# A change to a kernel

A Trainium2 kernel in Tile for eight cores. Each change is traced through the code before it is run; then its result is given, and at the end why.

## The inputs

From the reference program:

~~~python
D_MODEL = 1024
BATCH = 1
SEQ = 256
DEPTH = 2
CTX_LEN = 256
GRID_W = 64
GLA_HEADS = 4
GLA_DK = 64
GLA_DV = 128
GLA_KW = GLA_HEADS * GLA_DK
GLA_VW = GLA_HEADS * GLA_DV
DECAY_RANK = 16
GATE_NORMALIZER = 16.0
CHUNK = 64
CONV_CH = D_MODEL - GLA_VW
CONV_K = 3
MIX_W = GLA_VW + CONV_CH
PROJ_SIZES = (GLA_KW, GLA_KW, GLA_VW, GLA_VW, DECAY_RANK, DECAY_RANK, CONV_CH, CONV_CH, CONV_CH)
PROJ_W = sum(PROJ_SIZES)
D_FF = 2816
N_EXPERTS = 8
TOP_K = 2
D_FF_EXPERT = 3584
N_DENSE = (DEPTH + 1) // 2
N_MOE = DEPTH // 2
EPS = 1e-6
kernel_name = "hybrid_gla_shortconv_moe_dit"
_drawn_inputs = setup_float32
def setup_float32(seed: int = 0) -> dict:
    key = jax.random.key(0)
    ks = iter(jax.random.split(key, 32))
    nrm = lambda shape, scale: jax.random.normal(next(ks), shape, jnp.float32) * scale
    gain = lambda shape: 1.0 + nrm(shape, 0.02)
    d = D_MODEL
    return {
        "x": nrm((BATCH, SEQ, d), 1.0),
        "c": nrm((BATCH, d), 1.0),
        "ctx": nrm((BATCH, CTX_LEN, d), 1.0),
        "c_ctx": nrm((d,), 1.0),
        "w_mod": nrm((DEPTH, d, 6 * d), d ** -0.5),
        "b_mod": nrm((DEPTH, 6 * d), 0.02),
        "g_mix_pre": gain((DEPTH, d)),
        "g_mix_post": gain((DEPTH, d)),
        "w_in": nrm((DEPTH, d, PROJ_W), d ** -0.5),
        "w_decay": nrm((DEPTH, 2, DECAY_RANK, GLA_KW), DECAY_RANK ** -0.5),
        "b_decay": nrm((DEPTH, 2, GLA_KW), 0.5),
        "gla_norm": gain((DEPTH, GLA_DV)),
        "conv_w": nrm((DEPTH, CONV_K, CONV_CH), CONV_K ** -0.5),
        "w_out": nrm((DEPTH, MIX_W, d), MIX_W ** -0.5),
        "g_ffn_pre": gain((DEPTH, d)),
        "g_ffn_post": gain((DEPTH, d)),
        "w1": nrm((N_DENSE, d, D_FF), d ** -0.5),
        "w3": nrm((N_DENSE, d, D_FF), d ** -0.5),
        "w2": nrm((N_DENSE, D_FF, d), D_FF ** -0.5),
        "w_router": nrm((N_MOE, d, N_EXPERTS), d ** -0.5),
        "e_w1": nrm((N_MOE, N_EXPERTS, d, D_FF_EXPERT), d ** -0.5),
        "e_w3": nrm((N_MOE, N_EXPERTS, d, D_FF_EXPERT), d ** -0.5),
        "e_w2": nrm((N_MOE, N_EXPERTS, D_FF_EXPERT, d), D_FF_EXPERT ** -0.5),
    }
def setup_float32(seed=0):
    import zlib
    import numpy as np
    out = dict(_drawn_inputs(seed))
    spreads = {}
    factors = {'gla_norm': 4.047}
    for name, (base, spread) in spreads.items():
        noise = np.random.default_rng([zlib.crc32(name.encode()), seed]).standard_normal(out[name].shape)
        drawn = base * np.exp(spread * noise) if base else spread * noise
        out[name] = __import__('jax').numpy.asarray(drawn.astype(out[name].dtype))
    for name, factor in factors.items():
        out[name] = (out[name] * factor).astype(out[name].dtype)
    return out
def setup_inputs():
    return {k: jnp.asarray(v).astype(jnp.bfloat16) for k, v in setup_float32(0).items()}
~~~

## The kernel

This version passes the check below. Parts that the changes do not touch are left out, as marked.

~~~python
from contextlib import ExitStack
import ml_dtypes
import numpy as np
import concourse.bass as bass
from concourse import mybir
from concourse.kernels.custom_comms.mesh import (
    tile_mesh_allgather_device,
    tile_mesh_alltoall_device,
)
FP32 = mybir.dt.float32
BF = mybir.dt.bfloat16
I32 = mybir.dt.int32
# ... lines 13 to 16 left out
G8 = [list(range(8))]
SET6 = "natural_log_exp_and_others"
EPS = 1e-6
RB = 57344
# ... lines 21 to 32 left out
def _consts():
# ... lines 34 to 37 left out
    mask1 = np.ones((128, 2, 256))
# ... lines 39 to 47 left out
    cmb64 = (p[:, None] % 64 == p[None, :] % 64).astype(float)
    cmb32 = (p[:, None] % 32 == p[None, :] % 32).astype(float)
    iota = np.ascontiguousarray(np.broadcast_to(np.arange(256)[None, :], (128, 256)))
    f = (p < 64).astype(float)
    b = 1.0 - f
# ... lines 53 to 59 stand in the diff
        for q in range(16):
            k, sg_ = q // 2, q % 2
            if sg_ == (j % 64) // 32 and k // 4 == j // 64:
# ... lines 63 to 69 stand in the diff
    out = outs[0]
    ctx = ExitStack()
    with ctx:
# ... lines 73 to 84 left out
        P1 = ctx.enter_context(tc.sbuf_pool(name="persist", bufs=1))
        AR = ctx.enter_context(tc.sbuf_pool(name="arena", bufs=1))
        T1 = ctx.enter_context(ExitStack())
        T = T1.enter_context(tc.sbuf_pool(name="temps", bufs=1))
        PX = ctx.enter_context(ExitStack())
        PS = PX.enter_context(tc.psum_pool(name="ps", bufs=8))
        def ps(shape, dt=FP32, name="ps"):
            return PS.tile(shape, dt, name=name, tag="ps")
        def ar(shape, dt, off, name):
            return AR.tile(shape, dt, offset=off, name=name)
        def dep(inst, on, cls):
            tc.add_manual_dep(
                inst.ins, on.ins.name, mybir.DependencyInfo(cls, mybir.DependencyReason.DATA), reason="order"
            )
        Sync, NoSync = mybir.DependencyClass.Sync, mybir.DependencyClass.NoSync
        chain = []
        gates = []
# ... lines 102 to 111 left out
        xt = ar([128, 4, 1024], BF, RB + 12288, "xt")
        crow = P1.tile([28, 128], BF, name="crow")
        rows = T.tile([128, 128], BF, name="rows")
# ... lines 115 to 122 stand in the diff
        wmod0 = ar([128, 8, 768], BF, RB, "wmod0")
# ... lines 124 to 173 left out
        for nh in range(2):
# ... lines 175 to 185 left out
        wr = T.tile([128, 8, 8], BF, name="wr")
# ... lines 187 to 191 left out
        wout0 = load_wout(0, RB + 35328)
        fw13 = ar([128, 2, 8, 352], BF, RB + 55296, "fw13")
        wmod1 = ar([128, 8, 768], BF, 43008, "wmod1")
# ... lines 195 to 200 left out
        def load_layer0():
            load_fw13(1)
            for k in range(4):
                load(
# ... lines 205 to 210 stand in the diff
        load_fw13(0)
# ... lines 212 to 224 left out
        identb = cb[:, 0:128]
        onesb = cb[:, 128:256]
        ustrict = cb[:, 256:384]
        mask1 = cm[:, 0:512]
        mask2 = cm[:, 512:640].rearrange("p (g i) -> p g i", g=4)
# ... lines 230 to 235 stand in the diff
        cT = P1.tile([128, 28], FP32, name="cT")
# ... lines 237 to 246 left out
        sc = P1.tile([128, 4, 8], BF, name="sc")
        nc.vector.tensor_copy(sc[:, 0:2].rearrange("p s k -> p (s k)"), t_e[:])
# ... lines 249 to 268 stand in the diff
            return mods[:].rearrange("p r (j s) -> p (r j) s", s=2).rearrange("p (g k) s -> p g k s", g=6)
        def rstd(out_ap, ss, n):
            nc.scalar.activation(out_ap, ss, AF.Ln, scale=1.0 / n, bias=eps1)
            return nc.scalar.activation(out_ap, out_ap, AF.Exp, scale=-0.5)
# ... lines 273 to 275 left out
        def stats(s):
# ... lines 277 to 279 left out
            nc.vector.scalar_tensor_tensor(
                junk2[:], xt[:, 2 * s + 1, :], 1.0, xt[:, 2 * s + 1, :], ALU.mult, ALU.mult,
                accum_out=ss4[:, 2 * s + 1 : 2 * s + 2],
# ... lines 283 to 301 left out
        def evac_x(s, k):
# ... lines 303 to 305 left out
            else:
                nc.vector.tensor_scalar(
                    hT0[:, k, s, :], src, sc1[:, k, s : s + 1], sh1[:, k, s : s + 1], ALU.mult, ALU.add
                )
        stats(0)
# ... lines 311 to 317 stand in the diff
        nc.vector.tensor_copy(rowT[:], rt_ps[:])
# ... lines 319 to 333 left out
        def mixer(l, win, hS_w, hM_w, hM_r, early, window):
            bd = rowT[:, 84 + l : 85 + l]
            M_ps = ps([128, 2, 160])
            S_ps = ps([128, 2, 224])
            def proj_tok(p, hw, width):
                for t in range(2):
                    for i, k in enumerate(KORD):
                        nc.tensor.matmul(p[:, t, :], lhsT=hw(k, t), rhs=win[:, k, 0:width], start=(i == 0), stop=(i == 7))
            def proj(c0):
                p = ps([128, 256])
# ... lines 344 to 352 stand in the diff
                aT = T.tile([32, 256], BF, name=f"aT{s}")
# ... lines 354 to 360 stand in the diff
                if after is not None:
                    dep(i, after, NoSync)
                nc.scalar.activation(zt[:], zt[:], AF.Exp, scale=-1.0)
                return zt, nc.scalar.activation(zt[:], zt[:], AF.Ln, bias=1.0)
            def decay_sum(la, zt, s, after=None):
                i = nc.vector.tensor_tensor(la[:], la[:], zt[:], ALU.subtract)
                if after is not None:
                    dep(i, after, NoSync)
# ... lines 369 to 393 stand in the diff
            for i, w in enumerate((128, 64, 32)):
# ... lines 395 to 402 left out
            PB = PM.rearrange("p (b w) -> p b w", w=32)
# ... lines 404 to 415 stand in the diff
                n = e1 - e0
# ... lines 417 to 424 left out
            nc.scalar.activation(E[:, 2, :], D[:, 1, :], AF.Exp, scale=1.0 / 16)
            nc.scalar.activation(E[:, 3:5, :], D[:, 2:4, :], AF.Exp, scale=1.0 / 16)
# ... lines 427 to 436 stand in the diff
            vM = T.tile([128, 2, 128], BF, name="vM")
            nc.scalar.copy(vM[:], M_ps[:, :, 0:128])
            vS = T.tile([128, 2, 128], BF, name="vS")
            nc.scalar.copy(vS[:], S_ps[:, :, 0:128])
# ... lines 441 to 463 left out
                    blk(X1[r + w : r + 2 * w, jt, b0 : b0 + w], kb, li, 2 + li, b0 + w, b0 + 2 * w, b0, b0 + w)
# ... lines 465 to 472 stand in the diff
            Et_ps = ps([128, 2, 128], BF)
            for t in range(2):
                nc.tensor.transpose(Et_ps[:, t, :], EkS[:, 128 * t : 128 * t + 128], identb)
# ... lines 476 to 485 left out
            st = T.tile([128, 128], BF, name="st")
# ... lines 487 to 544 left out
        def row_source(srcs, after=None):
            n = len(srcs)
            tp = ps([16, 4, 128])
            for i, v in enumerate(srcs):
                nc.tensor.transpose(tp[:, i, :], v.rearrange("p k s -> p (k s)"), identf)
            rw = T.tile([16, 2, 4, 128], BF, name="rowsrc", tag="rowsrc")
            nc.scalar.copy(rw[:, 0, 0:n], tp[:, 0:n])
            i = nc.vector.tensor_tensor(rw[:, 1, 0:n], tp[:, 0:n], rw[:, 0, 0:n], ALU.subtract)
# ... lines 553 to 564 stand in the diff
                        )
                        dep(mm, pe, NoSync)
# ... lines 567 to 572 stand in the diff
            if plus1:
                nc.vector.scalar_tensor_tensor(t[:], mods[:, g], 1.0, gb, ALU.add, ALU.mult)
            else:
# ... lines 576 to 603 stand in the diff
            hw = width // halves
            for i in range(halves):
                sl_ = slice(hw * i, hw * i + hw)
                nc.vector.scalar_tensor_tensor(XS[:, sl_], t2[:, sl_], rr[:, 0:1], XS[:, sl_], ALU.mult, ALU.add)
# ... lines 608 to 629 stand in the diff
                        cc.remote_dma_broadcast_einops(
                            flat[q], owns[q][:].rearrange("p n b t -> p (n b t)"), remote_sem=cc.sems[q], repeat="R p f -> S p R f"
# ... lines 632 to 637 stand in the diff
            return b // 2, 2 * n + b % 2
        def silu_table(after):
            dep(nc.scalar.preload_act_table_set("silu_and_others"), after, NoSync)
        GG1 = T.tile([128, 512], FP32, name="GG1")
        SC2 = T.tile([128, 512], FP32, name="SC2")
        SH2 = T.tile([128, 512], FP32, name="SH2")
        GG2 = ar([128, 512], FP32, RB + 8192, "GG2")
        SC1b = ar([128, 512], FP32, RB + 10240, "SC1b")
        SH1b = ar([128, 512], FP32, RB + 51712, "SH1b")
        res = T.tile([128, 512], FP32, name="res")
        def early0():
# ... lines 649 to 655 stand in the diff
            win0,
            lambda k, t: hT0[:, k, 0, 128 * t : 128 * t + 128],
            lambda k, t: hT0[:, k, bass.ds(m_pe, 1), 128 * t : 128 * t + 128].rearrange("p a t -> p (a t)"),
            lambda k: hT0[:, k, bass.ds(m_pe, 1), :].rearrange("p a t -> p (a t)"),
            early0,
# ... lines 661 to 689 stand in the diff
        first = None
        for half in range(2):
            ks = [k for k in range(8) if pk(k)[0] == half]
            for f, fw in enumerate(FW):
                for w in range(2):
                    for i, k in enumerate(ks):
                        mm = nc.tensor.matmul(
# ... lines 697 to 702 left out
                        if half == 1:
                            first = first or mm
                if half == 1:
                    sl = T.tile([128, 512], FP32, name="sl", tag="w2", bufs=3)
                    last_silu = nc.scalar.activation(sl[:fw], fps[f, 0][:fw], AF.Silu)
                    nc.vector.tensor_tensor(ffu[:fw, f, :], fps[f, 1][:fw], sl[:fw], ALU.mult)
        mods1 = gather_mods(1, modown1)
        rw = row_source(
# ... lines 711 to 716 stand in the diff
        precv = ar([128, 8, 512], BF, RB + 28672, "precv")
        for s in range(8):
            p = ps([128, 512])
            for f, fw in enumerate((128, 128, 96)):
                for nh in range(2):
                    pe = nc.tensor.matmul(
# ... lines 723 to 727 left out
                        tile_position=(0, 64 * nh),
                    )
            if s % 2:
                act = nc.scalar.copy(psend[:, s, :], p[:])
            else:
# ... lines 733 to 749 stand in the diff
            nc.scalar.dma_start(
                out=xres[32 * dq : 32 * dq + 32, :], in_=res[64 * nh + 32 : 64 * nh + 64, 256 * half : 256 * half + 256]
# ... lines 752 to 754 left out
        for dst, lo in ((hM1, bass.ds(m_dve * 32, 32)), (hS1, slice(0, 32))):
# ... lines 756 to 764 left out
        wout1 = load_wout(1, RB + 57344)
        load_w2(0, 28672)
        load_w13(1, 0, 43008)
        GG1x, SC2x, SH2x = (T.tile([128, 512], FP32, name=n_)[:, 0:256] for n_ in ("GG1", "SC2", "SH2"))
        GG2x = P1.tile([128, 256], FP32, name="GG2x")
        rw = row_source(
            [
                combT(mods1, 4, gT(2, 1), True, "ct2")[:], combT(mods1, 2, gT(1, 1), False, "ct1")[:], mods1[:, 3],
# ... lines 773 to 782 stand in the diff
            return pre_
        Y, abt = [], []
        pre, mr1 = mixer(
# ... lines 786 to 790 left out
# ... lines 791 to 813 stand in the diff
        tpv = tp[:].rearrange("p b (n t) -> p b n t", n=4)
        HG = ar([128, 8, 8, 32], BF, RB, "HG")
        own = P1.tile([128, 4, 2, 32], BF, name="hown32")
        nc.vector.tensor_copy(own[:].rearrange("p n b t -> p b n t"), tpv)
        ownlo = P1.tile([128, 4, 2, 32], BF, name="hownlo")
# ... lines 819 to 832 stand in the diff
            cc.remote_dma_broadcast_einops(
                HGf, own[:].rearrange("p n b t -> p (n b t)"), remote_sem=cc.sems[0], repeat="R p f -> S p R f"
            )
# ... lines 836 to 842 stand in the diff
        T = ctx.enter_context(tc.sbuf_pool(name="moe", bufs=1, reuse_waits="tile"))
# ... lines 844 to 876 left out
        sel = T.tile([128, 2, 4], FP32, name="sel")
# ... lines 878 to 892 left out
        nc.vector.tensor_scalar(cnti[:, 1:3, :], cnt[:, 1:3, :], 1.0, None, ALU.add)
# ... lines 894 to 904 stand in the diff
        exi = nc.scalar.activation(dd[:], dd[:], AF.Exp)
        pre = nc.scalar.preload_act_table_set("silu_and_others")
        dep(pre, exi, NoSync)
# ... lines 908 to 912 left out
        wsel = T.tile([128, 2, 4], FP32, name="wsel")
# ... lines 914 to 917 left out
        _, ns = nc.values_load_multi_w_load_instructions(
# ... lines 919 to 924 left out
        sr1, sr2, sr3 = srs[0:4], srs[4:8], srs[8:12]
        hgs = {}
# ... lines 927 to 933 stand in the diff
                    nc.tensor.matmul(
                        gp[:, k2_, :].shape_from_register(sr1[e]),
# ... lines 936 to 940 left out
# ... lines 941 to 962 stand in the diff
            u = us.pop((e, f))
            for c in range(2):
                for nh in range(2):
# ... lines 966 to 971 left out
            if f == 6:
                for i in range(4):
                    if i % 2:
                        nc.scalar.copy(Yb[e][:, i, :], Y[i][:])
# ... lines 976 to 988 stand in the diff
                            ab[:, w, :].shape_from_register(sr1[e]),
                            lhsT=w13e[e, w][:, k, 128 * f : 128 * f + 128],
                            rhs=hgs[e][:, k, :].shape_from_register(sr1[e]),
# ... lines 992 to 1006 left out
# ... lines 1007 to 1037 stand in the diff
        s1 = T.tile([128, 1], FP32, name="s1")
        nc.scalar.activation(jk[:], y, AF.Square, accum_out=s1[:])
# ... lines 1040 to 1052 stand in the diff
~~~

## The check

Each version is built for the chip and then run in the instruction-level simulator with its race detector on. The run must end, and the outputs must be finite and agree with the reference within bounds. A version can fail by a data race, a semaphore race, a deadlock, NaN or inf, wrong values, a read of memory that it has not written, or a refusal by the build. The simulator fills memory that was never written with NaN and refuses most reads of bytes that still belong to an earlier tile. Tile gives a tile its slot at its first write; tiles of one tag take their slots in the order in which the code first writes them, while other ready work may be reordered; a deadlock over slots is found when the kernel is built.

## Change 1, to the kernel above

~~~diff
--- before.py
+++ after.py
@@ -53,7 +53,8 @@
     sg = (f - b) / 16.0
     cols = np.stack([f / 16, b / 16, -b, sg, -sg, EPS + 0 * f, 64 * EPS + 0 * f, -1 + 0 * f], axis=1)
     cf = np.concatenate([ident, cols], axis=1)
-    cg = np.concatenate([cmb64, cmb32], axis=1)
+    cmb16 = ((p[:, None] % 16 == p[None, :] % 16) & (p[:, None] // 64 == p[None, :] // 64)).astype(float)
+    cg = np.concatenate([cmb64, cmb32, cmb16], axis=1)
     sel64 = np.zeros((128, 4, 128))
     sel32 = np.zeros((128, 2, 128))
     for j in range(128):
@@ -63,7 +64,12 @@
                 sel64[q, k % 4, j] = 1.0
             if sg_ == 1 and k // 2 == j // 32:
                 sel32[q, k % 2, j] = 1.0
-    cs = np.concatenate([sel64.reshape(128, 512), sel32.reshape(128, 256)], axis=1)[0:16]
+    sel16 = np.zeros((128, 2, 128))
+    for j in range(128):
+        for k in range(8):
+            if k // 2 == (j // 16) % 4:
+                sel16[2 * k + 1, k % 2, j] = 1.0
+    cs = np.concatenate([sel64.reshape(128, 512), sel32.reshape(128, 256), sel16.reshape(128, 256)], axis=1)[0:16]
     return [v.astype(ml_dtypes.bfloat16) for v in (cb, cm, iota, cs)] + [v.astype(np.float32) for v in (cf, cg)]
 def kernel(tc, ins, outs):
     nc = tc.nc
@@ -115,8 +121,8 @@
         cb = P1.tile([128, 384], BF, name="cb")
         cm = T.tile([128, 640], BF, name="cm")
         cf = P1.tile([128, 136], FP32, name="cf")
-        cg = P1.tile([128, 256], FP32, name="cg")
-        csel = ar([16, 768], BF, RB + 53760, "csel")
+        cg = P1.tile([128, 384], FP32, name="cg")
+        csel = ar([16, 1024], BF, 55296, "csel")
         iotab = P1.tile([128, 256], BF, name="iotab")
         io4 = P1.tile([128, 4], FP32, name="io4")
         fl = T.tile([128, 2], FP32, name="fl")
@@ -205,6 +211,7 @@
                     wmod1[:, 2 * k : 2 * k + 2, :],
                     ins["w_mod"][1, 256 * k : 256 * k + 256].rearrange("(k p) c -> p k c", p=128),
                 )
+        def load_fw2():
             load(fw2[:, 0:2, :], ins["w2"][0, 0:256, :].rearrange("(k p) c -> p k c", p=128))
             load(fw2[0:96, 2, :], ins["w2"][0, 256:352, :])
             load(wr[:], ins["w_router"][0].rearrange("(k p) e -> p k e", p=128))
@@ -230,6 +237,7 @@
         identf = cf[:, 0:128]
         cmb64 = cg[:, 0:128]
         cmb32 = cg[:, 128:256]
+        cmb16 = cg[:, 256:384]
         maskf16, maskb16, nmaskb, sg, nsg, eps1, epsc, mone = (cf[:, 128 + i : 129 + i] for i in range(8))
         ct_ps = ps([128, 28], BF)
         nc.tensor.transpose(ct_ps[:], crow[:], identb[0:28, 0:28])
@@ -249,20 +257,26 @@
         nc.vector.tensor_tensor(
             sc[:, 2:4].rearrange("p s k -> p (s k)"), t_e[:], sc[:, 0:2].rearrange("p s k -> p (s k)"), ALU.subtract
         )
-        def compute_mods(l, wmod):
+        def compute_mods(l, wmod, after=None):
             mp = ps([128, 6, 4])
             for j in range(6):
                 for k in range(8):
-                    nc.tensor.matmul(
+                    mm = nc.tensor.matmul(
                         mp[:, j, :], lhsT=wmod[:, k, 128 * j : 128 * j + 128], rhs=sc[:, :, k], start=(k == 0), stop=(k == 7)
                     )
+                    if after is not None:
+                        dep(mm, after, NoSync)
+            return mp
+        def own_mods(l, mp, after=None):
             own = P1.tile([128, 12], FP32, name=f"modown{l}")
             ov_ = own[:].rearrange("p (j s) -> p j s", s=2)
-            nc.vector.tensor_tensor(
+            i = nc.vector.tensor_tensor(
                 ov_, mp[:, :, 0:2], cT[:, 16 + 6 * l : 22 + 6 * l].unsqueeze(2).to_broadcast([128, 6, 2]), ALU.add
             )
+            if after is not None:
+                dep(i, after, NoSync)
             nc.vector.tensor_tensor(ov_, ov_, mp[:, :, 2:4], ALU.add)
-            return own, mp
+            return own
         def gather_mods(l, own):
             mods = P1.tile([128, 8, 12], FP32, name=f"mods{l}")
             tile_mesh_allgather_device(tc, mods[:], own[:], "R p f -> S p R f", replica_groups=G8)
@@ -311,7 +325,7 @@
         for k in range(8):
             transpose_x(0, k)
         stats(1)
-        mods0 = gather_mods(0, compute_mods(0, wmod0)[0])
+        mods0 = gather_mods(0, own_mods(0, compute_mods(0, wmod0)))
         rt_ps = ps([128, 128], BF)
         nc.tensor.transpose(rt_ps[:], rows[:], identb)
         rowT = P1.tile([128, 128], FP32, name="rowT")
@@ -344,9 +358,11 @@
                 for i, k in enumerate(KORD):
                     nc.tensor.matmul(p[:], lhsT=win[:, k, c0 : c0 + 128], rhs=hM_r(k), start=(i == 0), stop=(i == 7))
                 return p
-            def decay_z(p, s):
+            def decay_z(p, s, after=None):
                 a_ = T.tile([128, 2, 32], BF, name=f"a{s}")
-                nc.vector.tensor_copy(a_[:], p[:, :, 128:160])
+                i = nc.vector.tensor_copy(a_[:], p[:, :, 128:160])
+                if after is not None:
+                    dep(i, after, NoSync)
                 aT_ps = ps([32, 2, 128], BF)
                 for t in range(2):
                     nc.tensor.transpose(aT_ps[:, t, :], a_[:, t, :], identb)
@@ -354,7 +370,7 @@
                 nc.vector.tensor_copy(aT[:], aT_ps[:].rearrange("p a b -> p (a b)"))
                 z_ps = ps([128, 256])
                 nc.tensor.matmul(z_ps[:], lhsT=wdec[:, l, :], rhs=aT[:], start=True, stop=True)
-                return z_ps
+                return z_ps, i
             def decay_ln(z_ps, s, after=None):
                 zt = T.tile([128, 256], FP32, name=f"zt{s}", tag=f"zt{s}")
                 i = nc.scalar.activation(zt[:], z_ps[:], AF.Abs, bias=bd)
@@ -369,25 +385,25 @@
                 C = T.tile([128, 256], FP32, name=f"C{s}", tag=f"C{s}")
                 nc.vector.tensor_tensor_scan(C[:], onesb[:, 0:1].to_broadcast([128, 256]), la[:], 0.0, ALU.mult, ALU.add)
                 bias2 = T.tile([128, 1], FP32, name=f"bias{s}")
-                nc.vector.scalar_tensor_tensor(la[:], la[:], nmaskb, C[:], ALU.mult, ALU.add)
+                i = nc.vector.scalar_tensor_tensor(la[:], la[:], nmaskb, C[:], ALU.mult, ALU.add)
                 nc.vector.tensor_tensor(bias2[:], C[:, 255:256], maskb16 if s == "M" else maskf16, ALU.mult)
-                return la, bias2
+                return la, bias2, i
+            if l == 0:
+                proj_tok(S_ps, hS_w, 224)
             proj_tok(M_ps, hM_w, 160)
-            zM = decay_z(M_ps, "M")
-            proj_tok(S_ps, hS_w, 224)
-            zS = decay_z(S_ps, "S")
+            zM, _ = decay_z(M_ps, "M")
             srcs = early()
             zS = decay_z(S_ps, "S")
             ztM, lnM = decay_ln(zM, "M")
             laM = T.tile([128, 256], FP32, name="laM")
             nc.vector.tensor_scalar(laM[:], zM[:], bd, 0.0, ALU.add, ALU.min)
-            PMt, biasM = decay_sum(laM, ztM, "M")
+            PMt, biasM, pmi = decay_sum(laM, ztM, "M")
             PM = PMt[:]
-            laS = T.tile([128, 256], FP32, name="laS")
-            nc.vector.tensor_scalar(laS[:], zS[:], bd, 0.0, ALU.add, ALU.min)
             q_ps = proj(288)
+            if l == 1:
+                proj_tok(S_ps, hS_w, 224)
             k_ps = proj(160)
-            ztS, _ = decay_ln(zS, "S", lnM)
+            zS, aSi = decay_z(S_ps, "S", pmi)
             k2 = T.tile([128, 256], FP32, name="k2", tag="k2")
             nc.scalar.copy(k2[:], k_ps[:])
             D = T.tile([128, 4, 256], FP32, name="D", tag="D")
@@ -404,12 +420,14 @@
             nc.vector.tensor_tensor(
                 D[:, 0, :].rearrange("p (b w) -> p b w", w=32), PB, PB[:, :, 15:16].to_broadcast([128, 8, 32]), ALU.subtract
             )
-            nc.vector.tensor_scalar(D[:, 0, :], D[:, 0, :], 640.0, -640.0, ALU.min, ALU.max)
+            dmax = nc.vector.tensor_scalar(D[:, 0, :], D[:, 0, :], 640.0, -640.0, ALU.min, ALU.max)
+            laS = T.tile([128, 256], FP32, name="laS")
+            dep(nc.vector.tensor_scalar(laS[:], zS[:], bd, 0.0, ALU.add, ALU.min), dmax, NoSync)
             E = T.tile([128, 6, 256], FP32, name="E", tag="E")
             qh = T.tile([128, 5, 256], BF, name="qh")
             def products(e0, e1):
                 n = e1 - e0
-                nc.vector.tensor_tensor(
+                return nc.vector.tensor_tensor(
                     qh[:, e0:e1], E[:, e0:e1, :], q_ps[:].unsqueeze(1).to_broadcast([128, n, 256]), ALU.mult
                 )
             def kproducts(e0, e1):
@@ -427,10 +445,12 @@
             products(2, 5)
             nc.scalar.activation(E[:, 1, :], D[:, 0, :], AF.Exp, scale=sg)
             expd = nc.scalar.activation(E[:, 5, :], D[:, 0, :], AF.Exp, scale=nsg)
+            ztS, _ = decay_ln(zS, "S", expd)
             kproducts(2, 5)
             products(1, 2)
             qprod = kproducts(5, 6)
             dep(nc.scalar.activation(E[:, 0, :], PM, AF.Exp, scale=sg, bias=biasM[:]), expd, NoSync)
+            dep(products(0, 1), qprod, NoSync)
             send = T.tile([128, 8, 2, 32], BF, name="mixsend")
             def tok8(ap):
                 return ap.rearrange("p (s t) -> p s t", t=32)
@@ -465,8 +485,7 @@
             for b0 in range(0, 256, 32):
                 jt, r = b0 // 128, b0 % 128
                 blk(X2[r : r + 32, jt, :], kb, 3, 1, b0, b0 + 32, b0, b0 + 32)
-            PSt, biasS = decay_sum(laS, ztS, "S", qprod)
-            products(0, 1)
+            PSt, biasS, _ = decay_sum(laS, ztS, "S", qprod)
             rw = row_source(srcs, qprod) if srcs else None
             EkS = T.tile([128, 256], BF, name="EkS")
             nc.scalar.activation(EkS[:], PSt[:], AF.Exp, scale=nsg, bias=biasS[:])
@@ -553,12 +572,12 @@
             if after is not None:
                 dep(i, after, NoSync)
             return rw
-        def row_consts(rw, outs_, wide, pe, engs):
+        def row_consts(rw, outs_, wide, pe, engs, cbase=None):
             nb = 4 if wide else 2
             for i, o in enumerate(outs_):
                 p = ps([128, nb, 128])
                 for b in range(nb):
-                    c0 = 128 * b if wide else 512 + 128 * b
+                    c0 = 128 * b + (0 if wide else cbase[i])
                     for q in range(2):
                         mm = nc.tensor.matmul(
                             p[:, b, :], lhsT=csel[:, c0 : c0 + 128], rhs=rw[:, q, i, :], start=(q == 0), stop=(q == 1)
@@ -567,6 +586,13 @@
                 eng, after = engs[i % 2]
                 fn = nc.scalar.copy if eng == "act" else nc.vector.tensor_copy
                 dep(fn(o, p[:].rearrange("p b c -> p (b c)")), after, NoSync)
+            return mm
+        def warm(n, after):
+            p = ps([128, 512])
+            for _ in range(n):
+                mm = nc.tensor.matmul(p[:], lhsT=identb, rhs=mask1, start=True, stop=True)
+                dep(mm, after, NoSync)
+                after = mm
         def combT(mods, g, gain, plus1, name):
             t = T.tile([128, 8, 2], FP32, name=name, bufs=2)
             gb = gain.unsqueeze(2).to_broadcast([128, 8, 2])
@@ -576,28 +602,33 @@
                 nc.vector.tensor_tensor(t[:], mods[:, g], gb, ALU.mult)
             return t
         def pre_norm(resv, SC, width, act, dve):
-            st = T.tile([128, 4], FP32, name="st4", bufs=2)
+            st = T.tile([128, 2, 4], FP32, name="st4", bufs=2)
             jk = T.tile([128, width], BF, name="jk", tag="jk")
-            dep(nc.scalar.activation(jk[:], resv, AF.Square, accum_out=st[:, 3:4]), act, NoSync)
+            dep(nc.scalar.activation(jk[:], resv, AF.Square, accum_out=st[:, 0, 3:4]), act, NoSync)
             XS = T.tile([128, width], FP32, name="XS", tag="w2", bufs=3)
             dep(nc.vector.tensor_tensor(XS[:], resv, SC, ALU.mult), dve, NoSync)
             return st, XS
-        def norm_chain(y, GG, SC, SH, cmb, width, resv, pre, out_half, halves, hdt=BF):
+        def norm_chain(ys, GG, SC, SH, cmb, width, resv, pre, out_half, halves, fill, hdt=BF):
             st, XS = pre
             jk = T.tile([128, width], BF, name="jk", tag="jk")
-            nc.scalar.activation(jk[:], y, AF.Square, accum_out=st[:, 0:1])
             t = T.tile([128, width], FP32, name="tn", tag="w2", bufs=3)
-            nc.vector.tensor_tensor(t[:], y, GG, ALU.mult)
             hb = T.tile([128, width], hdt, name="hb", tag="hb")
-            nc.vector.scalar_tensor_tensor(hb[:], t[:], 2.0, resv, ALU.mult, ALU.mult, accum_out=st[:, 1:2])
-            nc.scalar.activation(jk[:], t[:], AF.Square, accum_out=st[:, 2:3])
+            t2 = T.tile([128, width], FP32, name="tn2", tag="w2", bufs=3)
+            for i in range(2):
+                v = slice(width // 2 * i, width // 2 * (i + 1))
+                nc.vector.tensor_tensor(t[:, v], ys[i], GG[:, v], ALU.mult)
+                nc.scalar.activation(jk[:, v], ys[i], AF.Square, accum_out=st[:, i, 0:1])
+                nc.vector.scalar_tensor_tensor(
+                    hb[:, v], t[:, v], 2.0, resv[:, v], ALU.mult, ALU.mult, accum_out=st[:, i, 1:2]
+                )
+                nc.scalar.activation(jk[:, v], t[:, v], AF.Square, accum_out=st[:, i, 2:3])
+                nc.gpsimd.tensor_tensor(t2[:, v], t[:, v], SC[:, v], ALU.mult)
             sp = ps([128, 4])
-            nc.tensor.matmul(sp[:], lhsT=cmb, rhs=st[:], start=True, stop=True)
+            nc.tensor.matmul(sp[:], lhsT=cmb, rhs=st[:, 0, :], start=True, stop=False)
+            fill(nc.tensor.matmul(sp[:, 0:3], lhsT=cmb, rhs=st[:, 1, 0:3], start=False, stop=True))
             rr = T.tile([128, 8], FP32, name="rr", bufs=2)
             rstd(rr[:, 0:1], sp[:, 0:1], 1024)
             nc.vector.tensor_copy(rr[:, 4:8], sp[:])
-            t2 = T.tile([128, width], FP32, name="tn2", tag="w2", bufs=3)
-            nc.gpsimd.tensor_tensor(t2[:], t[:], SC, ALU.mult)
             nc.vector.scalar_tensor_tensor(rr[:, 3:4], rr[:, 6:7], rr[:, 0:1], rr[:, 5:6], ALU.mult, ALU.add)
             nc.vector.scalar_tensor_tensor(rr[:, 3:4], rr[:, 3:4], rr[:, 0:1], rr[:, 7:8], ALU.mult, ALU.add)
             last = rstd(rr[:, 1:2], rr[:, 3:4], 1024)
@@ -608,22 +639,20 @@
             for i in range(halves):
                 sl_ = slice(hw * i, hw * i + hw)
                 hi = nc.vector.scalar_tensor_tensor(hb[:, sl_], XS[:, sl_], rr[:, 1:2], SH[:, sl_], ALU.mult, ALU.add)
-                if i == halves - 1:
-                    upd = nc.vector.scalar_tensor_tensor(resv, t[:], rr[:, 0:1], resv, ALU.mult, ALU.add)
-                    dep(upd, hi, NoSync)
-                out_half(i, hb)
+                hi = out_half(i, hb) or hi
+            upd = nc.vector.scalar_tensor_tensor(resv, t[:], rr[:, 0:1], resv, ALU.mult, ALU.add)
+            dep(upd, hi, NoSync)
             return last, upd
-        def gather_half(recv, hook=None):
+        def gather_half(recv, hook):
             owns = [T.tile([128, 2, 2, 64], BF, name=f"hown{i}", tag=f"hown{i}") for i in range(2)]
             def f(i, hb):
                 tp = ps([128, 2, 128], BF)
                 for b in range(2):
                     pe = nc.tensor.transpose(tp[:, b, :], hb[:, 256 * i + 128 * b : 256 * i + 128 * b + 128], identb)
-                nc.vector.tensor_copy(owns[i][:].rearrange("p n b t -> p b n t"), tp[:].rearrange("p b (n t) -> p b n t", n=2))
+                ow = nc.vector.tensor_copy(owns[i][:].rearrange("p n b t -> p b n t"), tp[:].rearrange("p b (n t) -> p b n t", n=2))
                 if i == 0:
                     return
-                if hook is not None:
-                    hook.append(pe)
+                hook.append(pe)
                 flat = [t_[:].rearrange("p r k t -> p r (k t)") for t_ in recv]
                 with tc.collective(replica_groups=G8, shared_outs=flat, sems=2) as cc:
                     for q in range(2):
@@ -632,6 +661,7 @@
                         )
                     for q in range(2):
                         cc.wait_inc(cc.sems[q], 16, acquire=[flat[q]])
+                return ow
             return f
         def pk(k):
             n, b = k // 4, k % 4
@@ -649,7 +679,7 @@
             return [combT(mods0, 4, gT(2, 0), True, "ct2")[:], combT(mods0, 2, gT(1, 0), False, "ct1")[:], mods0[:, 3]]
         def window0(rw, pe, act, dve):
             dep(nc.vector.tensor_copy(res[:], xr[:]), dve, NoSync)
-            row_consts(rw, [SC2[:], GG1[:], SH2[:]], True, pe, (("act", act), ("dve", dve)))
+            warm(3, row_consts(rw, [SC2[:], GG1[:], SH2[:]], True, pe, (("act", act), ("dve", dve))))
             return pre_norm(res[:], SC2[:], 512, act, dve)
         pre, mr0 = mixer(
             0,
@@ -661,29 +691,36 @@
             window0,
         )
         def w_out_mm(mr, wout):
-            y = ps([128, 512])
+            ys = [ps([128, 256]) for _ in range(2)]
             first = None
-            for i in range(8):
-                a, h = i // 4, i % 4
-                for q in range(4):
-                    nh, s_ = q // 2, q % 2
-                    mm = nc.tensor.matmul(
-                        y[32 * q : 32 * q + 32, :],
-                        lhsT=mr[:, 2 * h + s_, 32 * a : 32 * a + 32],
-                        rhs=wout[:, i, 512 * nh : 512 * nh + 512],
-                        start=(i == 0),
-                        stop=(i == 7),
-                        tile_position=(0, 32 * q),
-                    )
-                    first = first or mm
-            return y, first
+            for half in range(2):
+                for i in range(8):
+                    a, h = i // 4, i % 4
+                    for q in range(4):
+                        nh, s_ = q // 2, q % 2
+                        c0 = 512 * nh + 256 * half
+                        mm = nc.tensor.matmul(
+                            ys[half][32 * q : 32 * q + 32, :],
+                            lhsT=mr[:, 2 * h + s_, 32 * a : 32 * a + 32],
+                            rhs=wout[:, i, c0 : c0 + 256],
+                            start=(i == 0),
+                            stop=(i == 7),
+                            tile_position=(0, 32 * q),
+                        )
+                        first = first or mm
+            return [y_[:] for y_ in ys], first
         y0, first = w_out_mm(mr0, wout0)
         gates.append(first)
         load_layer0()
         hT1 = [ar([128, 8, 4, 64], BF, RB + 12288 + 4096 * i, f"hT1_{i}") for i in range(2)]
-        last, upd = norm_chain(y0[:], GG1[:], SC2[:], SH2[:], cmb64, 512, res[:], pre, gather_half(hT1), 2)
+        tph, mp1 = [], []
+        last, upd = norm_chain(
+            y0, GG1[:], SC2[:], SH2[:], cmb64, 512, res[:], pre, gather_half(hT1, tph), 2,
+            lambda pe: mp1.append(compute_mods(1, wmod1, pe)),
+        )
         silu_table(last)
-        modown1, mp1 = compute_mods(1, wmod1)
+        modown1 = own_mods(1, mp1[0], upd)
+        warm(9, tph[0])
         ffu = T.tile([128, 3, 512], BF, name="ffu", tag="E")
         FW = (128, 128, 96)
         fps = {(f, w): ps([128, 512]) for f in range(3) for w in range(2)}
@@ -711,6 +748,7 @@
             [combT(mods1, 1, gT(0, 1), True, "ct2")[:], combT(mods0, 5, gT(3, 0), False, "ct1")[:], mods1[:, 0]]
         )
         gates.append(first)
+        load_fw2()
         win1 = load_win(1, RB + 73728)
         load_w13(0, 0, 0)
         psend = ar([128, 8, 512], BF, RB + 20480, "psend")
@@ -733,17 +771,23 @@
                 dve = nc.vector.tensor_copy(psend[:, s, :], p[:])
         dep(nc.scalar.preload_act_table_set(SET6), last_silu, NoSync)
         tile_mesh_alltoall_device(tc, precv[:], psend[:], "R p S f -> S p R f", replica_groups=G8)
-        row_consts(rw, [SC1b[:], GG2[:], SH1b[:]], True, pe, (("act", act), ("dve", dve)))
+        warm(8, row_consts(rw, [SC1b[:], GG2[:], SH1b[:]], True, pe, (("act", act), ("dve", dve))))
         pre = pre_norm(res[:], SC1b[:], 512, act, dve)
-        y = ps([128, 512])
-        for q in range(8):
-            mm = nc.tensor.matmul(y[:], lhsT=identb, rhs=precv[:, q, :], start=(q == 0), stop=(q == 7))
-            if q == 0:
-                gates.append(mm)
+        ys = [ps([128, 256]) for _ in range(2)]
+        for half in range(2):
+            for q in range(8):
+                mm = nc.tensor.matmul(
+                    ys[half][:], lhsT=identb, rhs=precv[:, q, 256 * half : 256 * half + 256], start=(q == 0), stop=(q == 7)
+                )
+                if half == 0 and q == 0:
+                    gates.append(mm)
         load_w13(0, 1, 14336)
         hT2 = [ar([128, 8, 4, 64], BF, RB + 4096 * i, f"hT2_{i}") for i in range(2)]
         tph = []
-        last, upd = norm_chain(y[:], GG2[:], SC1b[:], SH1b[:], cmb64, 512, res[:], pre, gather_half(hT2, tph), 2)
+        last, upd = norm_chain(
+            [y_[:] for y_ in ys], GG2[:], SC1b[:], SH1b[:], cmb64, 512, res[:], pre, gather_half(hT2, tph), 2,
+            lambda pe: warm(8, pe),
+        )
         xres = P1.tile([128, 256], FP32, name="xres")
         for dq in range(4):
             nh, half = dq // 2, dq % 2
@@ -773,10 +817,10 @@
                 combT(mods1, 5, gT(3, 1), False, "ct1")[:],
             ]
         )
-        row_consts(rw, [SC2x, GG1x, SH2x, GG2x[:]], False, tph[0], (("act", last), ("dve", upd)))
+        warm(8, row_consts(rw, [SC2x, GG1x, SH2x, GG2x[:]], False, tph[0], (("act", last), ("dve", upd)), (512, 512, 512, 768)))
         def window1(rw, pe, act, dve):
             Y.extend(ps([128, 512], name=f"Y{i}") for i in range(4))
-            abt.extend(ps([128, 2, 256], name=f"abt{i}") for i in range(2))
+            abt.extend(ps([128, 2, 256], name=f"abt{i}") for i in range(3))
             pre_ = pre_norm(xres[:], SC2x, 256, act, dve)
             for t_ in abt:
                 dep(nc.vector.memset(t_[:], 0.0), dve, NoSync)
@@ -791,23 +835,26 @@
             lambda: None,
             window1,
         )
-        y = ps([128, 256])
-        for i in range(8):
-            a, h = i // 4, i % 4
-            for dq in range(4):
-                mm = nc.tensor.matmul(
-                    y[32 * dq : 32 * dq + 32, :],
-                    lhsT=mr1[:, 2 * h + 1, 32 * a : 32 * a + 32],
-                    rhs=wout1[:, i, 256 * dq : 256 * dq + 256],
-                    start=(i == 0),
-                    stop=(i == 7),
-                    tile_position=(0, 32 * dq),
-                )
-                if i == 0 and dq == 0:
-                    gates.append(mm)
+        for half in range(2):
+            for i in range(8):
+                a, h = i // 4, i % 4
+                for dq in range(4):
+                    mm = nc.tensor.matmul(
+                        Y[half][32 * dq : 32 * dq + 32, 0:128],
+                        lhsT=mr1[:, 2 * h + 1, 32 * a : 32 * a + 32],
+                        rhs=wout1[:, i, 256 * dq + 128 * half : 256 * dq + 128 * half + 128],
+                        start=(i == 0),
+                        stop=(i == 7),
+                        tile_position=(0, 32 * dq),
+                    )
+                    if half == 0 and i == 0 and dq == 0:
+                        gates.append(mm)
         load_w13(1, 1, RB + 43008)
         h_out = []
-        norm_chain(y[:], GG1x, SC2x, SH2x, cmb32, 256, xres[:], pre, lambda i, h: h_out.append(h), 1, FP32)
+        _, upd = norm_chain(
+            [y_[:, 0:128] for y_ in Y[0:2]], GG1x, SC2x, SH2x, cmb32, 256, xres[:], pre, lambda i, h: h_out.append(h), 1,
+            lambda pe: None, FP32,
+        )
         tp = ps([128, 2, 128])
         for b in range(2):
             nc.tensor.transpose(tp[:, b, :], h_out[0][:, 128 * b : 128 * b + 128], identf)
@@ -819,14 +866,15 @@
         nc.vector.tensor_tensor(
             ownlo[:].rearrange("p n b t -> p b n t"), tpv, own[:].rearrange("p n b t -> p b n t"), ALU.subtract
         )
-        lt_ps = ps([8, 32])
+        lt_ps = Y[3][0:8, 0:32]
         for i, o in enumerate((own, ownlo)):
             for k in range(8):
                 nc.tensor.matmul(
-                    lt_ps[:], lhsT=wr[:, k, :], rhs=o[:, k // 2, k % 2, :], start=(i == 0 and k == 0), stop=(i == 1 and k == 7)
+                    lt_ps, lhsT=wr[:, k, :], rhs=o[:, k // 2, k % 2, :], start=(i == 0 and k == 0), stop=(i == 1 and k == 7)
                 )
         lt = P1.tile([8, 32], FP32, name="lt")
-        nc.vector.tensor_copy(lt[:], lt_ps[:])
+        lti = nc.vector.tensor_copy(lt[:], lt_ps)
+        dep(upd, lti, NoSync)
         ltall = P1.tile([8, 8, 32], FP32, name="ltall")
         HGf = HG[:].rearrange("p r k t -> p r (k t)")
         with tc.collective(replica_groups=G8, shared_outs=[HGf, ltall[:]], sems=2) as cc:
@@ -836,7 +884,7 @@
             inc = cc.remote_dma_broadcast_einops(ltall[:], lt[:], remote_sem=cc.sems[1], repeat="R p t -> S p R t")
             cc.wait_inc(cc.sems[0], 16, acquire=[HGf])
             cc.wait_inc(cc.sems[1], inc, acquire=[ltall[:]])
-        gpt = [ps([128, 2, 256], name=f"gpt{i}") for i in range(2)]
+        gpt = [ps([128, 2, 256], name="gpt")]
         for t_ in gpt:
             nc.vector.memset(t_[:], 0.0)
         T1.close()
@@ -894,11 +942,13 @@
         pos = T.tile([128, 2, 4], FP32, name="pos")
         nc.vector.tensor_copy(pos[:], pos_ps[:, 0:2, :])
         Pm = [T.tile([128, 2, 256], BF, name=f"Pm{e}") for e in range(4)]
-        def onehot(e, dst, scale):
+        def onehot(e, dst, scale, after=None):
             for t in range(2):
-                nc.vector.tensor_scalar(
+                i = nc.vector.tensor_scalar(
                     dst[:, t, :], iotab[:], pos[:, t, e : e + 1], scale[:, t, e : e + 1], ALU.is_equal, ALU.mult
                 )
+                if after is not None:
+                    dep(i, after, NoSync)
         onehot(0, Pm[0], sel)
         dd = T.tile([128, 2], FP32, name="dd")
         nc.vector.tensor_tensor(dd[:], m8[:, :, 1], m8[:, :, 0], ALU.subtract)
@@ -927,7 +977,7 @@
         def gather(e, kk):
             if kk == 0:
                 hgs[e] = T.tile([128, 8, 256], BF, name="hg", bufs=2)
-            gp = gpt[kk % 2]
+            gp = (gpt + abt)[kk] if e == 0 else gpt[0]
             for k2_ in range(2):
                 k = 2 * kk + k2_
                 for t in range(2):
@@ -941,22 +991,32 @@
             if kk % 2:
                 nc.scalar.copy(hgs[e][:, 2 * kk : 2 * kk + 2, :], gp[:])
             else:
-                nc.vector.tensor_copy(hgs[e][:, 2 * kk : 2 * kk + 2, :], gp[:])
+                ev.append(nc.vector.tensor_copy(hgs[e][:, 2 * kk : 2 * kk + 2, :], gp[:]))
+        ev = []
         for kk in range(4):
             gather(0, kk)
+        for e in range(1, 4):
+            onehot(e, Pm[e], sel, ev[-1])
         for t_ in Y[2:4]:
-            nc.vector.memset(t_[:], 0.0)
-        for e in range(1, 4):
-            onehot(e, Pm[e], sel)
+            dep(nc.vector.memset(t_[:], 0.0), ev[1], NoSync)
+        xres2 = T.tile([128, 256], FP32, name="xres2")
+        for q in range(4):
+            for t in range(2):
+                nc.scalar.dma_start(
+                    out=xres2[64 * t + 16 * q : 64 * t + 16 * q + 16, :], in_=xres[32 * q + 16 * t : 32 * q + 16 * t + 16, :]
+                )
         PT = [T.tile([128, 2, 256], BF, name=f"PT{e}") for e in range(4)]
         def make_pt(e):
             Pw = T.tile([128, 2, 256], BF, name="Pw", bufs=2)
-            onehot(e, Pw, wsel)
-            g = gpt[e % 2][:].rearrange("p a b -> p (a b)").bitcast(BF)[:, 0:512].rearrange("p (c x) -> p c x", c=2)
+            onehot(e, Pw, wsel, ev[1])
+            g = gpt[0][:].rearrange("p a b -> p (a b)").bitcast(BF)[:, 0:512].rearrange("p (c x) -> p c x", c=2)
             for t in range(2):
                 for c in range(2):
                     nc.tensor.transpose(g[:, c, 128 * t : 128 * t + 128], Pw[:, t, 128 * c : 128 * c + 128], identb)
-            nc.scalar.copy(PT[e][:], g)
+            for c in range(2):
+                nc.scalar.copy(
+                    PT[e][:, c].rearrange("p (t s a) -> p t s a", t=2, s=8), g[:, c].rearrange("p (s t a) -> p t s a", s=8, t=2)
+                )
         Yb = [T.tile([128, 4, 512], BF, name=f"Yb{e}") for e in range(4)]
         us = {}
         def phase2(e, f):
@@ -976,13 +1036,15 @@
                     else:
                         nc.vector.tensor_copy(Yb[e][:, i, :], Y[i][:])
         pend = []
+        nab = 0
         for e in range(4):
             if e == 1:
                 load_w13(3, 1, 0)
             if e == 2:
                 load_w2(3, 14336)
             for f in range(7):
-                ab = abt[f % 2]
+                ab = abt[nab % 3]
+                nab += 1
                 for w in range(2):
                     for k in range(8):
                         nc.tensor.matmul(
@@ -1007,31 +1069,34 @@
         for p in pend:
             phase2(*p)
         dep(nc.scalar.preload_act_table_set(SET6), last_silu, NoSync)
-        qsend = T.tile([128, 8, 256], BF, name="qsend", tag="hg", bufs=2)
+        qsend = T.tile([128, 2, 1024], BF, name="qsend", tag="hg", bufs=2)
         qrecv = T.tile([128, 8, 256], BF, name="qrecv", tag="hgt")
-        for s2 in range(4):
-            p = (abt + gpt)[s2]
-            for s in range(2):
-                S = 2 * s2 + s
-                for e in range(4):
-                    for c in range(2):
-                        for dq in range(4):
-                            o = p[32 * dq : 32 * dq + 32, s, :]
-                            r = Yb[e][:, 2 * c + dq // 2, 256 * (dq % 2) : 256 * (dq % 2) + 256]
-                            nc.tensor.matmul(
-                                o,
-                                lhsT=PT[e][:, c, 32 * S : 32 * S + 32],
-                                rhs=r,
-                                start=(e == 0 and c == 0),
-                                stop=(e == 3 and c == 1),
-                                tile_position=(0, 32 * dq),
-                            )
-            if s2 % 2:
-                nc.scalar.copy(qsend[:, 2 * s2 : 2 * s2 + 2, :], p[:])
-            else:
-                nc.vector.tensor_copy(qsend[:, 2 * s2 : 2 * s2 + 2, :], p[:])
-        tile_mesh_alltoall_device(tc, qrecv[:], qsend[:], "R p S f -> S p R f", replica_groups=G8)
-        y = gpt[0][:].rearrange("p a b -> p (a b)")[:, 0:256]
+        z = [p[:].rearrange("p a b -> p (a b)") for p in (abt + gpt)]
+        for t in range(2):
+            for nh in range(2):
+                order = [(0, 0), (0, 1)] + [(e, c) for e in range(1, 4) for c in (1, 0)]
+                for e, c in order:
+                    o, r = z[2 * t + nh], Yb[e][:, 2 * c + nh, :]
+                    if c:
+                        o, r = o.shape_from_register(sr2[e]), r.shape_from_register(sr2[e])
+                    nc.tensor.matmul(
+                        o, lhsT=PT[e][:, c, 128 * t : 128 * t + 128], rhs=r, start=((e, c) == (0, 0)), stop=((e, c) == (3, 0))
+                    )
+                if nh:
+                    nc.scalar.copy(qsend[:, t, 512:1024], z[2 * t + 1])
+                else:
+                    nc.vector.tensor_copy(qsend[:, t, 0:512], z[2 * t])
+        with tc.collective(replica_groups=G8, shared_outs=[qrecv[0:64], qrecv[64:128]], sems=2) as cc:
+            incs = [
+                cc.remote_dma_broadcast_einops(
+                    qrecv[64 * t : 64 * t + 64], qsend[:, t, :], remote_sem=cc.sems[t],
+                    rearrange="R (S a) (q f) -> S (q a) R f", sizes={"q": 4, "S": 8},
+                )
+                for t in range(2)
+            ]
+            for t in range(2):
+                cc.wait_inc(cc.sems[t], incs[t], acquire=[qrecv[64 * t : 64 * t + 64]])
+        y = Y[0][:, 0:256]
         for r in range(8):
             nc.tensor.matmul(y, lhsT=identb, rhs=qrecv[:, r, :], start=(r == 0), stop=(r == 7))
         jk = T.tile([128, 256], BF, name="jk2")
@@ -1040,13 +1105,13 @@
         t1 = T.tile([128, 256], FP32, name="t1")
         nc.vector.tensor_tensor(t1[:], y, GG2x[:], ALU.mult)
         sp1 = abt[0][:, 0, 0:1]
-        nc.tensor.matmul(sp1, lhsT=cmb32, rhs=s1[:], start=True, stop=True)
+        nc.tensor.matmul(sp1, lhsT=cmb16, rhs=s1[:], start=True, stop=True)
         rf = T.tile([128, 1], FP32, name="rf")
         rstd(rf[:], sp1, 1024)
         fin = T.tile([128, 256], BF, name="fin")
-        nc.vector.scalar_tensor_tensor(fin[:], t1[:], rf[:], xres[:], ALU.mult, ALU.add)
+        nc.vector.scalar_tensor_tensor(fin[:], t1[:], rf[:], xres2[:], ALU.mult, ALU.add)
         frecv = T.tile([128, 8, 256], BF, name="frecv")
         tile_mesh_allgather_device(tc, frecv[:], fin[:], "R p f -> S p R f", replica_groups=G8)
-        ov = out[0, :, :].rearrange("(r t) (q d) -> q t r d", t=32, q=4)
-        for dq in range(4):
-            (nc.sync, nc.scalar)[dq % 2].dma_start(out=ov[dq], in_=frecv[32 * dq : 32 * dq + 32, :, :])
+        ov = out[0, :, :].rearrange("(r t a) (q d) -> t q a r d", t=2, a=16, q=4)
+        for i in range(8):
+            (nc.sync, nc.scalar)[i % 2].dma_start(out=ov[i // 4, i % 4], in_=frecv[16 * i : 16 * i + 16, :, :])
~~~

### Trace

1. Hunks in order, no judgement.
- Constants: adds `cmb16` to `cg` (384 columns) and `sel16` to `cs` (1024 columns).
- Tiles: `cg` widens to [128, 384]; `csel` becomes [16, 1024] at arena offset 55296.
- `load_layer0` is split; `load_fw2` takes the fw2 and wr loads.
- `compute_mods` / `own_mods` are split, with order edges.
- `decay_z` returns a pair; `decay_sum` returns three values.
- The mixer moves `proj_tok(S_ps, ...)`, `laS`, `ztS` and `products(0, 1)`.
- `row_consts` gains `cbase`; `warm` is new.
- `norm_chain` works in column halves; `st4` in `pre_norm` is [128, 2, 4].
- The inner `f` of `gather_half` returns `ow`; `w_out_mm` and the FFN sum use two PSUM tiles.
- Layer 1: `abt` has three tiles, `gpt` one; w_out goes into `Y[0]`, `Y[1]`; router logits into `Y[3]`.
- MoE tail: `xres2`, permuted `PT`, a hand-made collective, `cmb16`, a new output layout.

2. Constants. `cmb16` joins partitions with equal p % 16 inside one half of 64, so each row sums four column quarters. `sel16` sets row 2k+1 for `k // 2 == (j // 16) % 4`. The widths 512 + 256 + 256 = 1024 match `csel`, and the bases (512, 512, 512, 768) pick sel32 three times and sel16 for `GG2x`. These shapes agree.

3. `csel` occupies 2048 bytes per partition, [55296, 57344). `wmod1` at 43008 has 8·768·2 = 12288 bytes and ends at 55296, so the two only touch. Does the later `load_w13(1, 0, 43008)` reach it? With 8·896·2 = 14336 bytes it would end at 57344 and cover `csel`, whose last reader, the `row_consts(... (512, 512, 512, 768))` call, comes later in the code. The load would then have to wait for the release of `csel`, which follows all of its accessors. The printed prerequisites of that `row_consts` (`rw`, `tph[0]`, `last`, `upd`) do not name the new weights. The body of `load_w13` is left out. No cycle shows in the printed lines; a delayed load is all that follows.

4. Mods. `compute_mods(1, wmod1, pe)` is called as `fill` after the second `sp` matmul, and `own_mods(1, mp1[0], upd)` follows. `mp1[0]` exists by then because `fill` ran inside `norm_chain`. Layer 0 calls both with `after=None`. The names resolve.

5. Mixer, layer 0 trip. The code after the change runs `if l == 0: proj_tok(S_ps, hS_w, 224)`, `proj_tok(M_ps, hM_w, 160)`, `zM, _ = decay_z(M_ps, "M")`, `srcs = early()`. Then comes the unchanged context line `zS = decay_z(S_ps, "S")`. `S_ps` has been written for t = 0, 1 over columns 0 to 223, so its slice `p[:, :, 128:160]` holds data. The result is now a pair held in `zS` and not used before the second call, `zS, aSi = decay_z(S_ps, "S", pmi)`, unpacks a proper one. Layer 0 is wasteful but reads written bytes.

6. Mixer, layer 1 trip. Who writes `S_ps` before that same context line? `S_ps = ps([128, 2, 224])` is a fresh tile made by this call of `mixer`. The first `proj_tok` for it is guarded by `l == 0` and skipped. `early()` is `lambda: None`. The removed line `proj_tok(S_ps, hS_w, 224)`, which stood ahead of both decay calls, is gone. The remaining write is `if l == 1: proj_tok(S_ps, hS_w, 224)`, placed after `q_ps = proj(288)`.

7. The call at the context line nevertheless executes `i = nc.vector.tensor_copy(a_[:], p[:, :, 128:160])` on `S_ps`, with no guard on `l`. This is 2·32 columns on 128 partitions of a tile that no instruction has written in program order. A dependency tracker works from earlier writes, and there are none; it can only make the later matmuls wait for this read. `after` is None here, so no manual edge delays it either. The copied value then enters two transposes, `aT` and the `wdec` matmul. That the final `zS` is overwritten later does not remove the read.

8. Could stale bank contents make the read harmless? A slot is assigned at first write, and none has happened. Any bank would hold either never-written NaN or bytes of an earlier tile. Both are refused as reads of memory that is not this tile's.

9. Norm chain. `st[:, 1, 3]` is never written, but the second matmul takes `st[:, 1, 0:3]`; column 3 comes from half 0 alone. The first `sp` matmul has `start=True` and the second has `start=False` in the same bank. The Trainium skill's PSUM page says a matmul without the clearing flag adds where the bit is set, so the sums are right. The GpSimd product uses `t`, `SC` and `t2`, all SBUF.

10. PSUM count in layer 1: four `Y`, three `abt` and one `gpt` make 8 buffers of one bank each. `sp` and `tp` take their banks before `gpt` is first written. `abt` of [128, 2, 256] fp32 is 2048 bytes, one bank. This fits as printed. Some of the lines after T1 closes are left out.

11. MoE tail. `PT` is reordered from (s t a) to (t s a), so lhsT columns 128t to 128t+127 carry S, a. The send splits 1024 columns into q, f, and the destination partition is 64t + 16q + a. `xres2` is built at 64t + 16q from `xres` row 32q + 16t, which matches. The output writes use `i // 4` = t and `i % 4` = q with partitions 16i, which matches too. `order` ends with (3, 0) at full size and starts with (0, 0) at full size, so every element is started before the register-sized parts add to it.

12. `ev` is defined before the first `gather` and gets entries at kk = 0 and 2, so `ev[1]` and `ev[-1]` exist. `gather(0, kk)` uses `(gpt + abt)[kk]`, four tiles for four trips; the `abt` tiles are memset in `window1` and `gpt` later, before T1 closes. Nothing here fails.

13. Weighing. The certain fault is step 7: in layer 1 the leftover `zS = decay_z(S_ps, "S")` reads `S_ps` ahead of its first write, on every schedule. It may surface when the build looks for the slot, as a refusal or a slot deadlock, or in the simulator, but its nature is a read of unwritten memory. The other new accesses close. The forecast is a failure by such a read.

Verdict before the run: it reads memory that it has not written, or goes out of bounds (chance of passing: 4 in 100).

### Result

The version read memory that it had not written, or went out of bounds.

~~~text
concourse.bass_interp.WorkerFailure: Worker process crashed during simulation: 1 (exit code 1), 2 (exit code 1), 3 (exit code 1), 4 (exit code 1), 5 (exit code 1), 7 (exit code 1), 8 (exit code 1)
Worker 1 raised RuntimeError: Attempt to read data for psum tensor ps_1269 (id: 76) accessed memory that's potentially conflicting with
- ps_1045 (line 98, id: 57)
- ps_1253 (line 98, id: 73)
~~~

## Trying a fix

Step 7 found it. Counted back over the printed tiles and instructions, `ps_1269` is layer 1's `S_ps`, and `ps_1253` the last `row_consts` tile, for `GG2x`; `ps_1045` is likely the `psend` tile of s = 6. The repair must drop the leftover, unused `zS` call.

~~~diff
--- before.py
+++ after.py
@@ -394,5 +394,4 @@
             zM, _ = decay_z(M_ps, "M")
             srcs = early()
-            zS = decay_z(S_ps, "S")
             ztM, lnM = decay_ln(zM, "M")
             laM = T.tile([128, 256], FP32, name="laM")
~~~

Only `zS, aSi = decay_z(S_ps, "S", pmi)` remains, and in both layers it follows `proj_tok(S_ps, hS_w, 224)`, so columns 128 to 159 hold data. The patch allocates two PSUM tiles fewer per mixer and adds no wait, so pressure on the eight banks can only fall. The other unpacked returns match. The remaining risk is a fault in the norm chain or the MoE tail, which the early stop may have hidden. Chance of passing: 88 in 100.

The patched version passed the check.

The pass confirms that dropping the leftover call is enough, and that the check finds no second fault behind it; the patched version was not run on a chip. The patch cures the fault: the read is gone, no order is added, and every part of the change stays. Only a dead computation goes. The reading of `ps_1045` was marked likely and rests partly on left-out lines. The printed code shows no better place to mend.

## Why change 1 failed

The deciding rule is the stated check: most reads of bytes that still belong to an earlier tile are refused, and this `tensor_copy` read is one of them. In the kernel before the change the same line was redundant, and the unconditional `proj_tok(S_ps, hS_w, 224)` ahead of it protected it. On a chip the stale values would be dead, since `zS` is rebound before use. Whether the read could collide with an access of the bank's former user was not tested.

The trace in hindsight. Steps 6 and 7 decided it. Of step 8's two alternatives, the message shows earlier tiles' bytes; of step 13's, the simulator, not the build, objected. Step 13's "The other new accesses close" went further than the trace had shown: step 3 left the `load_w13(1, 0, 43008)` wait to an unprinted body, step 10 left lines after T1 closes unread, and `warm` was not traced. The patched version keeps all of these and passes, so under this check neither the `csel` wait nor the PSUM count makes a deadlock, and no fault shows in `warm`, the norm chain or the MoE tail. No run tested any of them alone.

To carry over. When a write to a tile is moved or put under a condition, list every reader of that tile, duplicated unchanged lines included, and check on each path (here, for each layer) that a write of the bytes read comes first.
